# A change to a kernel

A Trainium2 kernel in Tile. Each change is traced through the code before it is run; then its result is given, and at the end why.

## The inputs

From the reference program:

~~~python
D_MODEL = 2048
BATCH = 1
SEQ = 256
DEPTH = 1
CHUNK = 64
D_MIX = D_MODEL
D_CONV = D_MIX // 2
CONV_GROUPS = 16
D_RWKV = D_MIX - D_CONV
RWKV_HEAD = 64
N_RWKV_HEADS = D_RWKV // RWKV_HEAD
CONV_WIDTH = 31
D_DECAY_LORA = 64
D_AAA_LORA = 64
D_GATE_LORA = 160
N_GROUPS = 4
EXPERTS_PER_GROUP = 8
N_EXPERTS = N_GROUPS * EXPERTS_PER_GROUP
TOP_K = 2
D_EXPERT = 512
MOE_BLOCK = 128
RMS_EPS = 1e-6
LN_EPS = 1e-5
GN_EPS = 64e-5
D_IN = 2 * D_CONV + 3 * D_RWKV + D_DECAY_LORA + D_AAA_LORA + D_GATE_LORA
D_SHIFT = D_IN - 2 * D_CONV
kernel_name = 'hybrid_conformer_rwkv7_hmoe_block'
_drawn_inputs = setup_inputs
def setup_inputs(seed: int = 0) -> dict:
    key = jax.random.key(seed)
    ks = jax.random.split(key, 28)
    f32 = jnp.float32
    L = DEPTH
    def nrm(k, shape, scale):
        return jax.random.normal(k, shape, f32) * scale
    return {
        'x': nrm(ks[0], (BATCH, SEQ, D_MODEL), 1.0),
        'norm_mix': 1.0 + nrm(ks[1], (L, D_MODEL), 0.02),
        'w_in': nrm(ks[2], (L, D_MODEL, D_IN), D_MODEL ** -0.5),
        'conv_dw': nrm(ks[3], (L, CONV_WIDTH, D_CONV), CONV_WIDTH ** -0.5),
        'conv_b': nrm(ks[4], (L, D_CONV), 0.02),
        'conv_ln_g': 1.0 + nrm(ks[5], (L, D_CONV), 0.02),
        'conv_ln_b': nrm(ks[6], (L, D_CONV), 0.02),
        'shift_mu': jax.random.uniform(ks[7], (L, D_SHIFT), f32),
        'w0': -1.0 + nrm(ks[8], (L, D_RWKV), 0.5),
        'w_lora_up': nrm(ks[9], (L, D_DECAY_LORA, D_RWKV), 0.1 * D_DECAY_LORA ** -0.5),
        'a0': nrm(ks[10], (L, D_RWKV), 0.5),
        'a_lora_up': nrm(ks[11], (L, D_AAA_LORA, D_RWKV), 0.1 * D_AAA_LORA ** -0.5),
        'g_lora_up': nrm(ks[12], (L, D_GATE_LORA, D_RWKV), D_GATE_LORA ** -0.5),
        'k_k': 0.85 + nrm(ks[13], (L, D_RWKV), 0.05),
        'k_a': 1.0 + nrm(ks[14], (L, D_RWKV), 0.05),
        'r_k': nrm(ks[15], (L, N_RWKV_HEADS, RWKV_HEAD), 0.1),
        'gn_g': 1.0 + nrm(ks[16], (L, D_RWKV), 0.02),
        'gn_b': nrm(ks[17], (L, D_RWKV), 0.02),
        'w_out': nrm(ks[18], (L, D_MIX, D_MODEL), D_MIX ** -0.5),
        'norm_ffn': 1.0 + nrm(ks[19], (L, D_MODEL), 0.02),
        'router_group_w': nrm(ks[20], (L, D_MODEL, N_GROUPS), D_MODEL ** -0.5),
        'router_group_b': nrm(ks[21], (L, N_GROUPS), 0.01),
        'router_expert_w': nrm(ks[22], (L, D_MODEL, N_EXPERTS), D_MODEL ** -0.5),
        'router_expert_b': nrm(ks[23], (L, N_EXPERTS), 0.01),
        'expert_w_gate': nrm(ks[24], (L, N_EXPERTS, D_MODEL, D_EXPERT), D_MODEL ** -0.5),
        'expert_w_up': nrm(ks[25], (L, N_EXPERTS, D_MODEL, D_EXPERT), D_MODEL ** -0.5),
        'expert_w_down': nrm(ks[26], (L, N_EXPERTS, D_EXPERT, D_MODEL), D_EXPERT ** -0.5),
        'norm_final': 1.0 + nrm(ks[27], (D_MODEL,), 0.02),
    }
def setup_inputs(seed=0):
    import zlib
    import numpy as np
    out = dict(_drawn_inputs(seed))
    spreads = {}
    factors = {'conv_ln_b': 2.809,
     'w_lora_up': 5.41,
     'k_k': 10.438,
     'gn_g': 3.181,
     'gn_b': 7.865,
     'router_group_b': 21.486,
     'router_expert_b': 12.391,
     'norm_final': 7.984,
     'conv_b': 2.779,
     'conv_ln_g': 3.537,
     'norm_ffn': 3.079}
    for name, (base, spread) in spreads.items():
        noise = np.random.default_rng([zlib.crc32(name.encode()), seed]).standard_normal(out[name].shape)
        drawn = base * np.exp(spread * noise) if base else spread * noise
        out[name] = __import__('jax').numpy.asarray(drawn.astype(out[name].dtype))
    for name, factor in factors.items():
        out[name] = (out[name] * factor).astype(out[name].dtype)
    return out
~~~

## The kernel

This version passes the check below. Parts that the changes do not touch are left out, as marked.

~~~python
import math
import numpy as np
import concourse.bass as bass
import concourse.tile as tile
import concourse.bacc as bacc
from concourse import mybir
from concourse.bass_utils import run_bass_kernel_spmd
F32 = mybir.dt.float32
F32R = mybir.dt.float32r
F16 = mybir.dt.float16
BF16 = mybir.dt.bfloat16
U8 = mybir.dt.uint8
I32 = mybir.dt.int32
AF = mybir.ActivationFunctionType
OP = mybir.AluOpType
AX = mybir.AxisListType
PSUM = bass.MemoryType.PSUM
D = 2048
T = 256
DC = 1024
NE = 32
CW = 31
LAM = math.exp(-0.5)
CEN = 0.5 * 128 * LAM
O_R, O_K, O_V, O_L = 2 * DC, 3 * DC, 4 * DC, 5 * DC
CAP = 64
NORM = -400
TAPS = -2500
LOW = -1500
GATHER = -24
STARTS = (0, 4, 1, 2, 5, 3, 6)
LORA = ((0, 6), (6, 5), (11, 5))
PSTART = ("l0", "l1", "l2", "l3", "s0", "s1", "s2", "s3", "l4", "l5", "b", *(f"l{k}" for k in range(6, 16)))
TOKENS = ((0, 4), (4, 4), (8, 4), (12, 2), (14, 2))
WSLOT = {4: "ylb", 5: "yla", 6: 0, 7: 1}
RING = 1024
NA, NB, ND, NEX = 6, 6, 3, 1
NXE = 3
CHAIN = 400
QUARTERS = [(512 * i, 512) for i in range(4)]
LAST = QUARTERS[:3] + [(1536, 256), (1792, 256)]
FINAL = [(i, slice(a, b)) for i in range(2) for a, b in ((0, 512), (512, 1024), (1024, 2048))]
def ORDER(A, B, C, D, E):
    return C[0:3] + B + A[0:2] + C[3:] + D + A[2:4] + E + A[4:]
BIG = 65536.0
PC = ["mu_r", "mu_k", "mu_v", "w0", "a0", "k_k", "k_a", "r_k", "gn_g", "gn_b",
      "conv_b", "ln_g", "ln_b"]
PCI = {n: i for i, n in enumerate(PC)}
INPUTS = ["xT", "w_in", "w_out", "pc", "dw", "mul", "nmix", "nffn_c", "wa_up", "g_up1", "g_up2",
          "rw", "rb", "nffn_p", "nfin", "w_lo", "w_outr", "w_gate", "w_up", "w_down"]
def bcast_rows(ap, n):
    return bass.AP(tensor=ap.tensor, offset=ap.offset, ap=[[0, 128], [1, n]])
class Parts:
    def __init__(self, tiles, n):
        self.tiles, self.n = tiles, n
    def __getitem__(self, k):
        n = self.n
        if isinstance(k, slice):
            return self.tiles[k.start // n][:, k.start % n:(k.stop - 1) % n + 1]
        return self.tiles[k // n][:, k % n]
class Block:
    def __init__(self, tc, ins, out, taps=None):
        self.tc = tc
        self.nc = tc.nc
        self.__dict__.update(ins)
        self.out = out
        self.taps = taps or {}
    def tap(self, name, ap):
        if name in self.taps:
            self.nc.gpsimd.dma_start(self.taps[name], ap)
    def first_consts(self):
        nc, P = self.nc, self.cst
        V = nc.vector
        self.ones = self.fcst.tile([128, 128], F32, name="ones")
        V.memset(self.ones, 1.0)
        self.ident = P.tile([128, 128], F32, name="ident")
        V.memset(self.ident, 1.0)
        nc.gpsimd.affine_select(self.ident, self.ident, pattern=[[-1, 128]], compare_op=OP.is_equal, fill=0.0,
                                base=0, channel_multiplier=1)
        col = P.tile([128, 5], F32, name="ccol")
# ... lines 81 to 83 left out
        self.nmix_s = self.fcst.tile([128, 16], F32, name="nmix_s")
        nc.scalar.dma_start(self.nmix_s, self.nmix)
    def const_tiles(self):
        nc, P = self.nc, self.cst
        V, G = nc.vector, nc.gpsimd
        t = lambda shape, dt, name: self.fcst.tile(shape, dt, name=name)
        scr = self.ypool.tile([128, D], F32, tag="mix", name="scr")
        used = 0
        def ts(shape, dt, name):
            nonlocal used
            n = math.prod(shape[1:])
            v = scr[:, used:used + n]
            used += n
            v = v if dt == F32 else v.bitcast(dt)
            return v if len(shape) == 2 else v.rearrange("p (a b) -> p a b", a=shape[1])
        def select(out, pattern, base, cm, op):
            G.affine_select(out, out, pattern=pattern, compare_op=op, fill=0.0, base=base,
                            channel_multiplier=cm)
        ident = self.ident
        self.blk = t([128, 128], F32, "blk")
        blkm = ts([128, 128], F32, "blkm")
# ... lines 105 to 110 left out
        self.cent = t([128, 128], F32, "cent")
        V.tensor_sub(self.cent, ident, blkm)
        f = ts([128, 4, 128], F32, "mkf")
        V.memset(f, 1.0)
        for i in range(4):
            select(f[:, i], [[1, 128]], 0, -1, OP.is_gt if i % 2 == 0 else OP.is_ge)
        self.mkP = t([128, 4, 128], U8, "mkP")
        V.tensor_copy(self.mkP, f)
# ... lines 119 to 127 left out
        G.iota(pp, pattern=[[0, 1]], base=0, channel_multiplier=1)
        V.tensor_tensor(jj2, jj, pp.to_broadcast([128, 128]), op=OP.bitwise_xor)
        xl = ts([128, 128], F32, "xl")
        V.tensor_mul(xl, jj2, low)
# ... lines 132 to 134 left out
        V.tensor_single_scalar(self.mkB1T, xu, 1.0, op=OP.is_equal)
# ... lines 136 to 142 left out
        self.iota64 = P.tile([128, 64], F32, name="iota64")
# ... lines 144 to 149 left out
    def small_loads(self):
        nc, P = self.nc, self.fcst
        q = nc.gpsimd
        def ld(name, shape, src):
            x = P.tile(shape, F32, name=name)
            self.after(q.dma_start(x, src), self.gate_in)
            return x
        self.mul_s = ld("mul_s", [128, 3], self.mul)
        self.pc_s = ld("pc_s", [128, len(PC), 8], self.pc)
        self.dw_s = ld("dw_s", [128, CW, 8], self.dw)
        self.nffnp_s = self.per.tile([128, 16], F32, name="nffnp_s")
        self.after(q.dma_start(self.nffnp_s, self.nffn_p), self.gate_in)
        self.rw_s = ld("rw_s", [128, 16, 36], self.rw)
        self.nffnc_s = ld("nffnc_s", [128, 16], self.nffn_c)
        self.rb_s = ld("rb_s", [128, 36], bcast_rows(self.rb, 36))
        V = nc.vector
        self.omul = P.tile([128, 3], F32, name="omul")
        V.tensor_scalar(self.omul, self.mul_s, -1.0, 1.0, op0=OP.mult, op1=OP.add)
        self.omu = P.tile([128, 3, 8], F32, name="omu")
        V.tensor_scalar(self.omu, self.pc_s[:, 0:3], -1.0, 1.0, op0=OP.mult, op1=OP.add)
        self.hw0 = P.tile([128, 2, 8], F32, name="hw0")
        V.tensor_scalar(self.hw0, self.pc_s[:, PCI["w0"]:PCI["a0"] + 1], 0.5, None, op0=OP.mult)
        V.tensor_scalar(self.dw_s, self.dw_s, 0.5, None, op0=OP.mult)
        self.hka = P.tile([128, 2, 8], F32, name="hka")
        V.tensor_scalar(self.hka[:, 0], self.pc_s[:, PCI["k_a"]], 0.5, None, op0=OP.mult)
        V.tensor_scalar(self.hka[:, 1], self.pc_s[:, PCI["k_a"]], -0.5, 1.0, op0=OP.mult, op1=OP.add)
        self.hgn = P.tile([128, 8], F32, name="hgn")
        V.tensor_scalar(self.hgn, self.pc_s[:, PCI["gn_g"]], -0.5, None, op0=OP.mult)
        self.hln = P.tile([128, 2, 8], F32, name="hln")
        V.tensor_scalar(self.hln, self.pc_s[:, PCI["ln_g"]:PCI["ln_b"] + 1], 0.5, None, op0=OP.mult)
    def after(self, inst, other, sync=True):
        kind = mybir.DependencyClass.Sync if sync else mybir.DependencyClass.NoSync
        self.tc.add_manual_dep(inst.ins, other.ins.name,
                               mybir.DependencyInfo(kind, mybir.DependencyReason.DATA), reason="order")
    def xt(self, k):
        return self.xT_s[k // 8][:, k % 8]
    def pcol(self, name, p):
        return self.pc_s[:, PCI[name], p:p + 1]
    def mm(self, *a, **k):
        self.nc.tensor.matmul(*a, **k)
    def bank(self, pool, shape, tag, **k):
        n = 1
        for s in shape[1:]:
            n *= s
        b = pool.tile([128, 512], F32, tag=tag, name=tag)
        v = b[:, 0:n]
        if len(shape) == 3:
            v = v.rearrange("p (a b) -> p a b", a=shape[1])
        return v
    def chunk(self, src, slot=None):
        n, w = src.shape[1:]
        if isinstance(slot, int):
            c = self.wlast[:, slot]
        else:
            pool, tag = (self.ypool, slot) if slot else (self.ring, "w")
            c = pool.tile([128, 2048], F32, tag=tag, name="w")
        v = c[:, 0:n * w].rearrange("p (a b) -> p a b", a=n)
        self.nc.sync.dma_start(v, src)
        return v
    def split(self, view):
        nc = self.nc
        hi = self.spl.tile([128, 4, 256], F32R, tag="hi", name="hi")
        lo = self.spl.tile([128, 4, 256], F32R, tag="lo", name="lo")
        hi, lo = (t[:, 0:view.shape[1], 0:view.shape[2]] for t in (hi, lo))
        nc.scalar.activation(hi, view, AF.Copy)
        nc.vector.tensor_sub(lo, view, hi.bitcast(F32))
        return hi, lo
    def proj(self, rows, k0, nk, xh, xl, x0, slot=None):
        cols = (0, 128)
        accs = [self.bank(self.pacc, [128, 256], "acc") for _ in cols]
        for b in range(0, nk, 8):
            nb = min(8, nk - b)
            with self.tc.high_priority(offset=2000):
                c = self.chunk(rows[:, k0 + b:k0 + b + nb], slot)
            for g in range(0, nb, 4):
                ng = min(4, nb - g)
                with self.tc.high_priority(offset=2000):
                    hi, lo = self.split(c[:, g:g + ng, :])
                for ci, cc in enumerate(cols):
# ... lines 229 to 236 left out
    def norm_in(self):
        nc = self.nc
        V, A = nc.vector, nc.scalar
        warm = self.tmp.tile([128, 1], F32, tag="t", name="warm")
        A.activation(warm, self.c_rms, AF.Sqrt)
        x = lambda k, n: self.xT_s[k // 8][:, k % 8:k % 8 + n]
        wl = []
        for step in STARTS:
            if step < 4:
                nc.sync.dma_start(x(4 * step, 4), self.xT[step])
            else:
                k, n = LORA[step - 4]
                c = self.chunk(self.w_lo[:, k:k + n])
                wl += [c[:, j] for j in range(n)]
        xn = [self.rwkv_parts(i, F32, "y") for i in range(2)]
        ss = self.bank(self.pmm, [128, 2], "mm")
        la = [self.bank(self.pacc, [128, 288], "acc") for _ in range(2)]
        sqs = []
        for g in range(4):
            for k in range(4 * g, 4 * g + 4):
                V.tensor_scalar(xn[k // 8][k % 8], self.xt(k), self.nmix_s[:, k:k + 1], None, op0=OP.mult)
            sq = self.spl.tile([128, 4, 256], F32, tag="hi" if g % 2 else "lo", name="nsq")
            A.activation(sq, x(4 * g, 4), AF.Square)
            V.tensor_add(sq[:, 0:2], sq[:, 0:2], sq[:, 2:4])
            V.tensor_add(sq[:, 0], sq[:, 0], sq[:, 1])
            sqs.append(sq)
        rs = self.lo.tile([128, 2], F32, name="rs")
        dg = self.tmp.tile([128, 2, 128], F32, tag="t", name="dg")
        rstd = self.bank(self.pmm, [128, 256], "mm")
        last = None
        def ordered(*a, **k):
            nonlocal last
            m = nc.tensor.matmul(*a, **k)
            if last is not None:
                self.after(m, last, sync=False)
            last = m
        for step in PSTART:
            n = int(step[1:] or 0)
            for i in range(2):
                ts = slice(128 * i, 128 * i + 128)
                if step[0] == "l":
                    ordered(la[i], xn[n // 8][n % 8][:, ts], wl[n], start=n == 0, stop=n == 15)
                elif step[0] == "s":
                    ordered(ss[:, i:i + 1], sqs[n][:, 0, ts], self.ones[:, 0:1],
                            start=n + i == 0, stop=n + i == 4)
                else:
                    if i == 0:
                        A.activation(rs, ss, AF.Sqrt, bias=self.c_rms, scale=1.0 / D)
                        self.gate_in = V.reciprocal(rs, rs)
                    V.tensor_scalar(dg[:, i], self.ident, rs[:, i:i + 1], None, op0=OP.mult)
                    ordered(rstd[:, ts], self.ones, dg[:, i], start=True, stop=True)
        yh, yl = (Parts([self.ypool.tile([128, 8, 256], F32R, tag=n + h, name=n + h) for h in "ab"], 8)
                  for n in ("yh", "yl"))
        for g in range(8):
            s = slice(2 * g, 2 * g + 2)
            y = xn[g // 4][2 * (g % 4):2 * (g % 4) + 2]
            V.tensor_mul(y, y, rstd[:, None, :].to_broadcast([128, 2, 256]))
            A.activation(yh[s], y, AF.Copy)
            self.gate_y = V.tensor_sub(yl[s], y, yh[s].bitcast(F32))
        self.yh, self.yl = yh, yl
        self.la, self.rs = la, rs
    def rwkv_parts(self, i, dt, name):
        return Parts([self.mp.tile([128, n, 256], dt, tag=f"m{i}{h}", name=f"{name}{i}{h}")
                      for h, n in (("a", 6), ("b", 2))], 6)
    def w_in_cols(self, c0):
        return self.proj(self.w_in[c0 // 256], 0, 16, self.yh, self.yl, 0)
    def shift(self, ps, mu, omu, out):
        nc = self.nc
        nc.scalar.activation(out, ps, AF.Copy, scale=omu)
        nc.vector.scalar_tensor_tensor(out[:, 1:256], ps[:, 0:255], mu, out[:, 1:256],
                                       op0=OP.mult, op1=OP.add)
    def tt(self, name, shape=(128, 256), dt=F32):
        return self.tmp.tile(list(shape), dt, tag="t", name=name)
    def lg(self, name, shape=(128, 256), dt=F32, bufs=2):
        return self.tmp.tile(list(shape), dt, tag=name, name=name, bufs=bufs)
    def lora(self):
        nc = self.nc
        ps = [self.bank(self.pmm, [128, 256], "mm") for _ in range(3)]
        for i in range(2):
            lt = self.mix[:, 2 * i:2 * i + 2].rearrange("p a b -> p (a b)")[:, 0:288]
            nc.scalar.activation(lt, self.la[i], AF.Copy, scale=self.rs[:, i:i + 1])
            for p, c in zip(ps, (0, 128, 160)):
                nc.tensor.transpose(p[:, 128 * i:128 * i + 128], lt[:, c:c + 128], self.ident)
        T1 = self.lo.tile([128, 256], F32, name="T1")
        G1 = self.lo.tile([128, 256], F32, name="G1")
        G2 = self.lo.tile([128, 256], F32, name="G2")
        for i, (p, t) in enumerate(zip(ps, (T1, G1, G2))):
            self.shift(p, self.mul_s[:, i:i + 1], self.omul[:, i:i + 1], t)
        nc.scalar.activation(T1[0:64], T1[0:64], AF.Tanh)
        for t in (G1, G2):
            nc.scalar.activation(t, t, AF.Tanh, scale=0.5)
            nc.vector.tensor_scalar(t, t, 0.5, 0.5, op0=OP.mult, op1=OP.add)
        self.T1, self.G1, self.G2 = T1, G1, G2
        self.tap("T1", T1)
    def rwkv_decay(self, p):
        nc = self.nc
        V, A = nc.vector, nc.scalar
# ... lines 334 to 341 left out
        sw = self.tt("sw")
        A.activation(sw, zw, AF.Tanh, bias=self.hw0[:, 0, p:p + 1], scale=0.5)
        av = self.lg("av")
        A.activation(av, za, AF.Tanh, bias=self.hw0[:, 1, p:p + 1], scale=0.5)
        c = self.tt("c")
        for j in range(2):
# ... lines 348 to 351 left out
        A.activation(Ph[:, :, 1:129], c.rearrange("p (a b) -> p a b", a=2), AF.Exp, bias=self.c_cen,
                     scale=-0.5 * LAM)
        ncen = self.ncen
        Pi = self.tt("Pi")
        A.activation(Pi, c, AF.Exp, bias=ncen, scale=0.5 * LAM)
        scl = self.lg("scl", (128, 1))
        A.activation(scl, c[:, 127:128], AF.Exp, scale=-0.5 * LAM)
        s.update(p=p, cs=cs, Ph=Ph, Pi=Pi, av=av, scl=scl)
        return s
    def rwkv_k(self, s, kps):
        nc = self.nc
        V, A, p = nc.vector, nc.scalar, s["p"]
# ... lines 364 to 366 left out
        sq = self.tt("sq")
        A.activation(sq, ks, AF.Square, scale=self.pcol("k_k", p))
        ss = self.bank(self.pmm, [128, 256], "mm")
        self.mm(ss, self.blk, sq, start=True, stop=True)
# ... lines 371 to 379 left out
        AR = self.lg("AR", (128, 2, 2, 128))
# ... lines 381 to 383 left out
        V.scalar_tensor_tensor(bt, av, 1.0, kk, op0=OP.add, op1=OP.mult)
        V.scalar_tensor_tensor(bt, bt, -0.25, Pi, op0=OP.mult, op1=OP.mult)
        A.activation(av, av, AF.Identity, scale=self.hka[:, 0, p:p + 1], bias=self.hka[:, 1, p:p + 1])
        V.tensor_mul(ks, ks, av)
        kt = self.lg("kt")
# ... lines 389 to 392 left out
        V, p, AR, Ph = nc.vector, s["p"], s["AR"], s["Ph"]
# ... lines 394 to 404 left out
        V, p = self.nc.vector, s["p"]
# ... lines 406 to 416 left out
    def rwkv_mats(self, s):
        nc = self.nc
        V, A = nc.vector, nc.scalar
        MB, DT1 = self.MB[s["p"] % 2], self.DT1[s["p"] % 2]
# ... lines 421 to 433 left out
        at = self.inv.tile([128, 4, 128], F16, tag="at", name="at", bufs=2)
        A.activation(at, MB[:, :, 0:128], AF.Copy)
        s.update(MB=MB, at=at)
# ... lines 437 to 439 left out
        s["D1"] = self.inv.tile([128, 4, 128], F16, tag="dd", name="dd", bufs=3)
# ... lines 441 to 448 left out
    def rwkv_inv(self, s):
        nc = self.nc
        V, A = nc.vector, nc.scalar
        at, MB = s["at"], s["MB"]
        dd, dt = s["D1"], self.DT1[s["p"] % 2]
        b4 = lambda m: m[:, None, :].to_broadcast([128, 4, 128])
        inv = lambda tag, dt_, bufs: self.inv.tile([128, 4, 128], dt_, tag=tag, name=tag, bufs=bufs)
# ... lines 456 to 504 left out
    def own(self, ps, stride):
        t = ps.rearrange("p a b -> p (a b)")
        return bass.AP(tensor=t.tensor, offset=t.offset, ap=[t.ap[0], [stride, 2], [1, 64]])
    def rwkv_out(self, s):
        nc = self.nc
        V, A = nc.vector, nc.scalar
        p = s["p"]
        TT, MB, tl, AR = s["TT"], s["MB"], s["tl"], s["AR"]
# ... lines 513 to 518 left out
        X = self.lg("X", (128, 2, 128))
# ... lines 520 to 522 left out
        for c in range(2):
# ... lines 524 to 530 left out
            U = self.lg("U", (128, 128))
            for h in range(2):
                A.activation(U[:, hs[h]], u[:, h, hs[h]], AF.Copy)
            if c == 0:
                sp = self.bank(self.pmm, [128, 128], "mm")
                self.mm(sp, tl[:, 2], U, start=True, stop=False)
                self.mm(sp, tl[:, 3], tl[:, 0], start=False, stop=True)
                for h in range(2):
                    A.activation(S1[hs[h], hs[h]], sp[hs[h], hs[h]], AF.Copy, scale=s["scl"][hs[h]])
            y = self.bank(self.pmm, [128, 128], "mm")
            if c == 1:
                self.mm(y, S1, AR[:, 1, 1, :], start=True, stop=False)
            for k in range(2):
                for h in range(2):
                    lhs = (U if k == 0 else tl[:, c])[:, hs[h]]
                    o = 128 if k == 0 else 384
                    self.mm(y[hs[h]], lhs, MB[:, 2 * h + c, o:o + 128],
                            start=k == 0 and c == 0, stop=k == 1)
            A.activation(ys[:, 128 * c:128 * c + 128], y, AF.Copy)
        if p == 0:
            self.tap("ys", ys)
# ... lines 552 to 556 left out
        y2 = self.tt("y2")
        A.activation(y2, yc, AF.Square, scale=0.125)
        var = self.bank(self.pmm, [128, 256], "mm")
        self.mm(var, self.blk, y2, start=True, stop=True)
        sd = self.tt("sd")
        A.activation(sd, var, AF.Abs_reciprocal_sqrt, bias=self.c_gn)
        V.tensor_mul(ys, yc, sd)
        A.activation(sd, sd, AF.Square)
        V.scalar_tensor_tensor(sd, var, self.c_gn, sd, op0=OP.add, op1=OP.mult)
        V.scalar_tensor_tensor(ys, sd, -3.0, ys, op0=OP.add, op1=OP.mult)
        A.activation(ys, ys, AF.Identity, scale=self.hgn[:, p:p + 1], bias=self.pcol("gn_b", p))
        V.tensor_add(ys, ys, s["bv"])
        g = self.bank(self.pmm, [128, 256], "mm")
# ... lines 570 to 572 left out
        self.hilo(ys, self.mr[0][p], self.mr[1][p])
        self.tap(f"mix{p}", ys)
    def conv_gate(self, j, gate):
        sg = self.lg("sg")
        self.nc.scalar.activation(sg, gate, AF.Tanh, scale=0.5)
        return sg
    def conv_taps(self, js, vals, sgs):
        V = self.nc.vector
        for j, val, sg in zip(js, vals, sgs):
            V.scalar_tensor_tensor(self.UP[j % 2][:, CW - 1:], sg, 1.0, val, op0=OP.add, op1=OP.mult)
        for w in range(CW):
            for j in js:
                c, u, d = self.mix[:, j], self.UP[j % 2][:, w:w + 256], self.dw_s[:, w, j:j + 1]
                if w == 0:
                    self.nc.scalar.activation(c, u, AF.Identity, scale=d, bias=self.pcol("conv_b", j))
                else:
                    V.scalar_tensor_tensor(c, u, d, c, op0=OP.mult, op1=OP.add)
    def conv_norm(self):
        nc = self.nc
        V, A = nc.vector, nc.scalar
        mean = self.bank(self.pcn, [128, 256], "cn")
        for j in range(8):
            self.mm(mean, self.ones, self.mix[:, j], start=j == 0, stop=j == 7)
        var = self.bank(self.pcn, [128, 256], "cn")
        for j in range(8):
            V.scalar_tensor_tensor(self.mix[:, j], mean, -1.0 / DC, self.mix[:, j], op0=OP.mult, op1=OP.add)
            d2 = self.lg("sg")
            A.activation(d2, self.mix[:, j], AF.Square)
            self.mm(var, self.ones, d2, start=j == 0, stop=j == 7)
        rstd = self.ypool.tile([128, 256], F32, tag="yha", name="lnr")
        A.activation(rstd, var, AF.Sqrt, bias=self.c_ln, scale=1.0 / DC)
        V.reciprocal(rstd, rstd)
        for j in range(8):
            c = self.mix[:, j]
            V.tensor_mul(c, c, rstd)
            sg = self.lg("sg")
            A.activation(sg, c, AF.Tanh, scale=self.hln[:, 0, j:j + 1], bias=self.hln[:, 1, j:j + 1])
            A.activation(c, c, AF.Identity, scale=self.hln[:, 0, j:j + 1], bias=self.hln[:, 1, j:j + 1])
            V.scalar_tensor_tensor(c, sg, 1.0, c, op0=OP.add, op1=OP.mult)
    def hilo(self, src, hi, lo):
        self.nc.scalar.activation(hi, src, AF.Copy)
        self.nc.vector.tensor_sub(lo, src, hi.bitcast(F32))
    def start(self):
        tc = self.tc
        with tc.high_priority(offset=100000):
            self.first_consts()
            self.norm_in()
        self.rwkv_tiles()
        with tc.issue_after(self.gate_y.ins):
            self.small_loads()
        self.const_tiles()
    def rwkv_tiles(self):
        G = self.nc.gpsimd
        st = self.inv
        self.MB = [st.tile([128, 4, 512], F32, name=f"MB{i}", bufs=1) for i in range(2)]
        self.S1 = [st.tile([128, 128], F32, name=f"S1{i}", bufs=1) for i in range(2)]
        self.UP = [st.tile([128, CW - 1 + 256], F32, name=f"UP{i}", bufs=1) for i in range(2)]
        self.EP = {b: st.tile([128, 4, 128], F16, name=f"EP{b}", bufs=1) for b in (2, 4, 8, 16, 32, 64)}
        self.id16 = st.tile([128, 1, 128], F16, name="id16", bufs=1)
        self.DT1 = [st.tile([128, 4, 128], F16, name=f"DT1{i}", bufs=1) for i in range(2)]
        for i in range(2):
            G.memset(self.MB[i], 0.0)
            G.memset(self.S1[i], 0.0)
            G.memset(self.UP[i][:, 0:CW - 1], 0.0)
    def front(self):
        tc, nc = self.tc, self.nc
        self.mix = self.ypool.tile([128, 8, 256], F32, tag="mix", name="mix")
        self.mr = [self.rwkv_parts(i, F32R, "mr") for i in range(2)]
        V = nc.vector
        V.tensor_copy(self.id16[:, 0], self.ident)
        for i in range(2):
            V.tensor_scalar(self.MB[i][:, :, 0:128], self.ident[:, None, :].to_broadcast([128, 4, 128]), -1.0, None,
                            op0=OP.mult)
        for e in [*self.DT1, *self.EP.values()]:
            nc.scalar.activation(e, self.ident[:, None, :].to_broadcast([128, 4, 128]), AF.Copy)
        self.lora()
        for step in ("c0", "r0", "c1", "r1", "c2", "r2", "c3", "n", "r3"):
            d = int(step[1:] or 0)
            if step[0] == "r":
                self.rwkv_duo(d)
            elif step[0] == "c":
                self.conv_duo(d)
            else:
                with tc.high_priority(offset=NORM):
                    self.conv_norm()
        for kt in range(16):
            nc.gpsimd.tensor_scalar(self.rw_s[:, kt], self.rw_s[:, kt], self.nffnc_s[:, kt:kt + 1], None,
                                    op0=OP.mult)
    def mix_out(self):
        m = self.ap.tile([128, 2, 8, 256], F32R, tag="vt", name="m")
        self.mh, self.ml = ([m[:, i, j] for j in range(8)] for i in range(2))
        self.w_out_pass(8, 6, *self.mr, 0)
        for j in range(8):
            self.hilo(self.mix[:, j], self.mh[j], self.ml[j])
        self.tap("mix", self.mix)
        self.w_out_pass(0, 8, self.mh, self.ml, 0, WSLOT)
        with self.tc.high_priority(offset=2000):
            self.load_rest()
    def rwkv_duo(self, d):
# ... lines 672 to 679 left out
        for i in range(2):
            self.rwkv_v(ss[i], ps[i])
        with self.tc.high_priority(offset=CHAIN):
            for s in ss:
                self.rwkv_mats(s)
# ... lines 685 to 688 left out
    def conv_duo(self, d):
        ps = self.w_in_cols(DC + 256 * d)
        sg = [self.conv_gate(2 * d + i, ps[i]) for i in range(2)]
        ps = self.w_in_cols(256 * d)
        with self.tc.high_priority(offset=TAPS):
            self.conv_taps((2 * d, 2 * d + 1), ps, sg)
    def w_out_pass(self, k0, nk, xh, xl, x0, slots={}):
        for b in range(8):
            ps = self.proj(self.w_out[b], k0, nk, xh, xl, x0, slots.get(b))
            for i in range(2):
                h = self.xt(2 * b + i)
                self.nc.vector.tensor_add(h, h, ps[i])
    def load_rest(self):
        self.wrest = []
        for k in range(2):
            c = self.ring.tile([128, 2048], F32, tag="w", name="w")
            self.nc.sync.dma_start(c, self.w_outr[128 * k:128 * k + 128])
            self.wrest.append(c)
    def rest_block(self, b):
        accs = [self.bank(self.pacc, [128, 256], "acc") for _ in range(2)]
        cs = slice(256 * b, 256 * b + 256)
        hi, lo = (t[:, b % 3] for t in self.wsp)
        with self.tc.high_priority(offset=2000):
            for k in range(2):
                self.nc.scalar.activation(hi[:, k], self.wrest[k][:, cs], AF.Copy)
                self.nc.vector.tensor_sub(lo[:, k], self.wrest[k][:, cs], hi[:, k].bitcast(F32))
        for i in range(2):
            c = slice(128 * i, 128 * i + 128)
            for k in range(2):
                for w, x in ((hi, 0), (hi, 1), (lo, 0)):
                    self.mm(accs[i], w[:, k, c], self.mr[x][6 + k], start=k == 0 and w is hi and x == 0,
                            stop=k == 1 and w is lo)
        return accs
    def w_out_rest(self):
        nc = self.nc
        V, A = nc.vector, nc.scalar
        self.wsp = [self.mp.tile([128, 3, 2, 256], F32R, tag=t, name=t) for t in ("m0a", "m1a")]
        self.acc = self.ap.tile([128, 2, D], F32, tag="acc", name="acc")
        self.vt = self.ap.tile([128, 2, 16, 128], F32, tag="vt", name="vt")
        self.lt = self.bank(self.pcn, [128, 2, 36], "cn")
        self.sqs = self.per.tile([128, 2, len(TOKENS)], F32, name="sqs")
        self.rstd = self.per.tile([128, 2], F32, name="rstd")
        def stats(b):
            for i in range(2):
                ts = slice(128 * i, 128 * i + 128)
                for n in (2 * b, 2 * b + 1):
                    self.mm(self.lt[:, i], self.xt(n)[:, ts], self.rw_s[:, n], start=n == 0 and i == 0,
                            stop=n == 15 and i == 1)
        for b in range(8):
            ps = self.rest_block(b)
            with self.tc.high_priority(offset=500):
                for i in range(2):
                    h = self.xt(2 * b + i)
                    V.tensor_add(h, h, ps[i])
            if b == 3:
# ... lines 744 to 767 left out
    def route(self):
        nc = self.nc
        V, A = nc.vector, nc.scalar
        rt = lambda name, shape, dt=F32, tag=None: self.rt.tile([128] + shape, dt, name=name, tag=tag or name)
        rstd = self.rstd
        V.tensor_reduce(rstd, self.sqs, axis=AX.X, op=OP.add)
        A.activation(rstd, rstd, AF.Sqrt, bias=self.c_rms, scale=1.0 / D)
        V.reciprocal(rstd, rstd)
        L = rt("L", [2, 36])
# ... lines 777 to 812 left out
        pos = self.per.tile([128, 2, 32], F32, name="pos")
# ... lines 814 to 818 left out
    def route_weights(self, pg):
        nc = self.nc
        V, A = nc.vector, nc.scalar
        rt = lambda name, shape, dt=F32, tag=None: self.rt.tile([128] + shape, dt, name=name, tag=tag or name)
# ... lines 823 to 827 left out
        V.tensor_reduce(ps, pe, axis=AX.X, op=OP.add)
# ... lines 829 to 833 left out
        V.tensor_scalar(dn, e2, 1.0, None, op0=OP.add)
# ... lines 835 to 837 left out
        W = self.per.tile([128, 2, 4, 8], F32, name="W")
# ... lines 839 to 850 left out
        self.ovf = self.per.tile([1, 1], F32, name="ovf")
        V.tensor_reduce(self.ovf, mt[0:1, :], axis=AX.X, op=OP.max)
        self.ovi = self.per.tile([1, 1], I32, name="ovi")
        V.tensor_copy(self.ovi, self.ovf)
    def slot_map(self, wk, cols, scale, tag="S"):
        S = wk.tile([128, 2, 128], F32, tag=tag, name="S", bufs=2 if tag == "hid" else None)
        for i in range(2):
            for j in range(2):
                c = cols[j]
                self.mapped = self.nc.vector.tensor_scalar(S[:, i, 64 * j:64 * j + 64], self.iota64, self.pos[:, i, c:c + 1],
                                                           scale(i, c), op0=OP.is_equal, op1=OP.mult)
        return S
    def token_map(self, wk, cols):
        return self.slot_map(wk, cols, lambda i, c: self.rstd[:, i:i + 1])
    def gate_map(self, wk, pg, cols):
        V = self.nc.vector
        S = self.slot_map(wk, cols, lambda i, c: self.W[:, i, c:c + 1], "hid")
        ps = self.bank(pg, [128, 2, 128], "gt")
        for i in range(2):
            self.nc.tensor.transpose(ps[:, i], S[:, i], self.ident)
        flat = ps.rearrange("p a b -> p (a b)")
        gate = wk.tile([128, 1], F32, tag="gate", name="gate", bufs=2)
        V.tensor_reduce(gate, flat, axis=AX.X, op=OP.add)
        ST = wk.tile([128, 2, 128], F32R, tag="ST", name="ST")
        V.tensor_single_scalar(ST.rearrange("p a b -> p (a b)"), flat, 0.0, op=OP.is_gt)
        return gate, ST
    def gather(self, wk, pg, S, g, n=4):
        xe = wk.tile([128, 4, 128], F32, tag="xe", name="xe", bufs=NXE)
        for a in range(0, 4, n):
            k0 = 4 * g + a
            ps = self.bank(pg, [128, n, 128], "gt")
            for j in range(n):
                for i in range(2):
                    self.mm(ps[:, j], self.vt[:, i, k0 + j, :], S[:, i], start=i == 0, stop=i == 1)
            self.nc.vector.tensor_mul(xe[:, a:a + n], ps,
                                      self.nffnp_s[:, k0:k0 + n, None].to_broadcast([128, n, 128]))
        return xe
    def pair(self, wk, pg, py, pgu, load, cols, xe, S, nxt=None, mid=None, late=(), **down):
        gu = self.up_banks(pgu)
        nx = []
        for g in range(4):
            if g >= len(xe):
                xe.append(self.gather(wk, pg, S, g))
            self.expert_up(gu, xe[g], load, g)
            if g == 0:
                for f in late:
                    f()
                if len(xe) == 3:
                    xe.append(self.gather(wk, pg, S, 3))
        if mid is not None:
            mid()
        gate, ST = self.gate_map(wk, pg, cols)
        if nxt is not None:
            S = self.token_map(wk, nxt)
            nx.append(self.gather(wk, pg, S, 0))
        hT = self.hidden(wk, pg, *gu)
        def more(g):
            if nxt is not None:
                nx.append(self.gather(wk, pg, S, g))
        more(1)
        hT = hT()
        more(2)
        late = self.expert_down(wk, py, hT, gate, ST, load, **down)
        return nx, S, late
    def up_banks(self, pgu):
        return self.bank(pgu, [128, 512], "g"), self.bank(pgu, [128, 512], "u")
    def expert_up(self, gu, xe, load, g):
        for which, ps in enumerate(gu):
            cs = [load(which, j, g) for j in range(2)]
            for a in range(4):
                for j in range(2):
                    js = slice(64 * j, 64 * j + 64)
                    self.mm(ps[js], xe[:, a, js], cs[j][:, a, :], start=g + a == 0, stop=g + a == 6)
    def hidden(self, wk, pg, gp, up):
        nc = self.nc
        V, A = nc.vector, nc.scalar
        sg = wk.tile([128, 512], F32, tag="s", name="sg")
        A.activation(sg, gp, AF.Silu)
        hids = []
        for f in range(0, 4, 2):
            hid = wk.tile([128, 2, 128], F32, tag="hid", name="hid", bufs=2)
            V.tensor_mul(hid, *(t.rearrange("s (p f) -> s f p", f=4)[:, f:f + 2] for t in (sg, up)))
            hids.append(hid)
        def rest():
            ps = self.bank(pg, [128, 4, 128], "gt")
            for f in range(4):
                nc.tensor.transpose(ps[:, f], hids[f // 2][:, f % 2], self.ident)
            hT = wk.tile([128, 4, 128], F32, tag="s", name="hT")
            A.activation(hT, ps, AF.Copy)
            return hT
        return rest
    def expert_down(self, wk, py, hT, gate, ST, load, pieces=QUARTERS, after=None, behind=1):
        nc = self.nc
        V, A = nc.vector, nc.scalar
        if after is not None:
            A.activation(self.fs1[:, 0:1], hT[:, 0, 0:1], AF.Sqrt, bias=self.c_rms, scale=0.0)
        todo = []
        def combine(c0, w, yh, yl):
            for i in range(2):
                cb = self.bank(py, [128, w], "cb")
                self.mm(cb, ST[:, i], yh, start=True, stop=False)
                self.mm(cb, ST[:, i], yl, start=False, stop=True)
                a = self.acc[:, i, c0:c0 + w]
                V.tensor_add(a, a, cb)
            if after is not None:
                after(c0, w)
        for c0, w in pieces:
# ... lines 958 to 963 left out
            yh = wk.tile([128, 512], F32R, tag="yh", name="yh", bufs=2)[:, 0:w]
            yl = wk.tile([128, 512], F32R, tag="yl", name="yl")[:, 0:w]
            A.activation(yh, yp, AF.Copy, scale=gate)
            V.scalar_tensor_tensor(yl, yp, gate, yh.bitcast(F32), op0=OP.mult, op1=OP.subtract)
            todo.append(lambda a=(c0, w, yh, yl): combine(*a))
            if len(todo) > behind:
                todo.pop(0)()
        return todo
    def wsrc(self, which, e, q):
        if which < 2:
            w = (self.w_gate, self.w_up)[which][e]
            return w.rearrange("(p a) f -> p a f", a=16)[:, 4 * q:4 * q + 4, :]
        c0, n = q
        return self.w_down[e, c0 // 512][:, :, c0 % 512:c0 % 512 + n]
    def expert_chunk(self, rings, which, e, q):
        r = rings[self.nchunk % len(rings)]
        self.nchunk += 1
        return self.fetch(r[0].tile([128, 2048], F32, tag=r[1], name="w"), which, e, q)
    def fetch(self, c, which, e, q):
        src = self.wsrc(which, e, q)
        v = c[:, 0:4 * src.shape[2]].rearrange("p (a b) -> p a b", a=4)
        self.nc.sync.dma_start(v, src)
        return v
    def final_tiles(self):
        nfb, *self.fin = (self.ring.tile([128, D], F32, tag="w", name=n) for n in ("nfb", "fin0", "fin1"))
        self.nfr = self.fin[0][0:1, :]
        self.nc.gpsimd.dma_start(self.nfr, self.nfin)
        self.one_row = self.fin[1][0:1, 0:128]
        self.nc.vector.memset(self.one_row, 1.0)
        self.nfb = nfb
        self.fs1 = self.per.tile([128, 2], F32, name="fs1")
        self.fss = self.per.tile([128, 2, len(LAST)], F32, name="fss")
    def final_gain(self, pg):
        for c0, w in QUARTERS:
            ps = self.bank(pg, [128, w], "gt")
            self.mm(ps, self.one_row, self.nfr[:, c0:c0 + w], start=True, stop=True)
            self.nc.scalar.activation(self.nfb[:, c0:c0 + w], ps, AF.Copy)
    def final_part(self, c0, w):
        k = [c for c, _ in LAST].index(c0)
        cs = slice(c0, c0 + w)
        for i in range(2):
            self.nc.scalar.activation(self.fin[i][:, cs], self.acc[:, i, cs], AF.Square,
                                      accum_out=self.fss[:, i, k:k + 1])
            self.nc.vector.tensor_mul(self.fin[i][:, cs], self.acc[:, i, cs], self.nfb[:, cs])
    def final_norm(self):
        V, A = self.nc.vector, self.nc.scalar
        s1 = self.fs1
        V.tensor_reduce(s1, self.fss, axis=AX.X, op=OP.add)
        A.activation(s1, s1, AF.Sqrt, bias=self.c_rms, scale=1.0 / D)
        V.reciprocal(s1, s1)
        for i, c in FINAL:
            o = self.fin[i][:, c]
            V.tensor_scalar(o, o, s1[:, i:i + 1], None, op0=OP.mult)
            self.nc.sync.dma_start(self.out[128 * i:128 * i + 128, c], o)
    def overflow(self):
        tc, nc = self.tc, self.nc
        V = nc.vector
        rv = nc.values_load(self.ovi[0:1, 0:1], min_val=0, max_val=255)
        with tc.If(rv >= CAP):
            with tc.tile_pool(name="ov", bufs=1) as wk, \
                    tc.tile_pool(name="ovg", bufs=1, space=PSUM) as pg, \
                    tc.tile_pool(name="ovy", bufs=1, space=PSUM) as py:
                V.tensor_scalar(self.pos, self.pos, -float(CAP), None, op0=OP.add)
                with tc.For_i(0, T // CAP - 1, 1):
                    with tc.For_i(0, NE // 2, 1) as pr:
                        def load(which, j, q):
                            c = wk.tile([128, 2048], F32, tag="ow", name="ow", bufs=4)
                            return self.fetch(c, which, pr * 2 + j, q)
                        S = self.token_map(wk, (0, 1))
                        xe = [self.gather(wk, pg, S, g) for g in range(2)]
# ... lines 1034 to 1036 left out
                        for t in (self.pos, self.W):
                            r = wk.tile([128, 2, 32], F32, tag="rot", name="rot")
# ... lines 1039 to 1045 left out
    def run(self):
        tc, nc = self.tc, self.nc
        from contextlib import ExitStack
        P = lambda name, bufs, side="left", **k: tc.tile_pool(name=name, bufs=bufs, side=side,
                                                              reuse_waits="tile", **k)
        with ExitStack() as top:
            E = top.enter_context
            self.cst = E(P("cst", 1))
            self.per = E(P("per", 1))
            self.ring = E(P("ringA", NA))
            self.nchunk = 0
            self.xT_s = [self.ring.tile([128, 8, 256], F32, tag="w", name="xT_s") for _ in range(2)]
            with P("yp", 1, "right") as self.ypool:
                with ExitStack() as fw, ExitStack() as pf:
                    F = fw.enter_context
# ... lines 1061 to 1067 left out
                    with ExitStack() as rk:
                        R = rk.enter_context
                        self.lo = R(P("lo", 1, "right"))
                        self.tmp = R(P("tmp", 8, "right"))
                        self.inv = R(P("inv", 1, "right"))
                        self.start()
# ... lines 1074 to 1076 left out
                    self.wlast = self.ap.tile([128, 2, 2048], F32, tag="acc", name="wlast")
# ... lines 1078 to 1083 left out
                with ExitStack() as ex:
                    X = ex.enter_context
# ... lines 1086 to 1090 left out
                    B = [(rb, f"b{i}") for i in range(NB)]
                    Ds = [(rd, f"d{i}") for i in range(ND)]
                    Es = [(re, f"e{i}") for i in range(NEX)]
                    C = [(self.ypool, n) for n in ("yhb", "yha", "mix", "ylb", "yla")]
                    A = [(self.ring, "w")] * NA
                    rings = ORDER(A, B, C, Ds, Es)
                    S = self.token_map(wk, (0, 1))
                    mapped = self.mapped
                    def weights():
                        with tc.issue_after(mapped.ins):
                            self.route_weights(pg)
                    with tc.manual_schedule(engines={mybir.EngineType.PE}):
                        xe = [self.gather(wk, pg, S, 0, 2)]
                        late = ()
                        for pr in range(NE // 2):
                            load = lambda w, j, q: self.expert_chunk(rings, w, 2 * pr + j, q)
                            last = pr + 1 == NE // 2
                            if last:
                                rings = [r for r in rings if r[0] is not self.ring]
                                self.final_tiles()
                                late = [*late, lambda: self.final_gain(pg)]
                            xe, S, late = self.pair(wk, pg, py, pgu, load, (2 * pr, 2 * pr + 1), xe, S,
                                                    None if last else (2 * pr + 2, 2 * pr + 3),
                                                    None if pr else weights, late,
                                                    **(dict(pieces=LAST, after=self.final_part) if last else {}))
                        for f in late:
                            f()
                    self.final_norm()
            self.overflow()
def pack(inputs):
    g = {k: np.asarray(v) for k, v in inputs.items()}
    f = {}
# ... lines 1123 to 1155 left out
def kernel(**inputs):
    arrays = pack(inputs)
    nc = bacc.Bacc("TRN2", target_bir_lowering=False, num_devices=1, dynamic_dma_scratch_size=RING)
    ins = {n: nc.dram_tensor(f"in_{n}_dram", a.shape, mybir.dt.from_np(a.dtype), kind="ExternalInput").ap()
           for n, a in arrays.items()}
    out = nc.dram_tensor("out_0_dram", (T, D), F32, kind="ExternalOutput").ap()
    with tile.TileContext(nc) as tc:
        Block(tc, ins, out).run()
    nc.compile()
    r = run_bass_kernel_spmd(nc, [{f"in_{n}_dram": a for n, a in arrays.items()}], core_ids=[0])
    return r.results[0]["out_0_dram"].reshape(1, T, D)
~~~

## The check

Each version is built for the chip and then run in the instruction-level simulator with its race detector on. The run must end, and the outputs must be finite and agree with the reference within bounds. A version can fail by a data race, a semaphore race, a deadlock, NaN or inf, wrong values, a read of memory that it has not written, or a refusal by the build. The simulator fills memory that was never written with NaN and refuses most reads of bytes that still belong to an earlier tile. Tile gives a tile its slot at its first write; tiles of one tag take their slots in the order in which the code first writes them, while other ready work may be reordered; a deadlock over slots is found when the kernel is built. The race detector takes semaphore waits and drains, with what follows from them, as order. Queue order serves between TensorE's matmuls and transposes, except in the row-tile case below; on another engine it does not order a compute instruction's write after an earlier compute instruction's read, whatever the distance. It also counts as data races, when nothing orders them, two engines on one PSUM bank and 32-partition quadrant, reads included; two matmuls from different row tiles of one tiling mode into one bank and quadrant; and two Pool instructions in which different Q7 cores both read or both write the same 16 partitions, the cores being counted from each operand's start partition. A wait on an engine's compute instruction covers its earlier compute instructions. Most reads of SBUF or PSUM bytes last written under another tensor's name are refused, padding included.

## Change 1, to the kernel above

~~~diff
--- before.py
+++ after.py
@@ -28,9 +28,9 @@
 TAPS = -2500
 LOW = -1500
 GATHER = -24
-STARTS = (0, 4, 1, 2, 5, 3, 6)
+STARTS = (0, 4, 1, 2, 3, 5, 6)
 LORA = ((0, 6), (6, 5), (11, 5))
-PSTART = ("l0", "l1", "l2", "l3", "s0", "s1", "s2", "s3", "l4", "l5", "b", *(f"l{k}" for k in range(6, 16)))
+PSTART = (*(f"l{k}" for k in range(6)), "s0", "s1", "s2", "s3", "l6", "b", *(f"l{k}" for k in range(7, 16)))
 TOKENS = ((0, 4), (4, 4), (8, 4), (12, 2), (14, 2))
 WSLOT = {4: "ylb", 5: "yla", 6: 0, 7: 1}
 RING = 1024
@@ -253,10 +253,14 @@
         la = [self.bank(self.pacc, [128, 288], "acc") for _ in range(2)]
         sqs = []
         for g in range(4):
-            for k in range(4 * g, 4 * g + 4):
-                V.tensor_scalar(xn[k // 8][k % 8], self.xt(k), self.nmix_s[:, k:k + 1], None, op0=OP.mult)
             sq = self.spl.tile([128, 4, 256], F32, tag="hi" if g % 2 else "lo", name="nsq")
             A.activation(sq, x(4 * g, 4), AF.Square)
+            for k in range(4 * g, 4 * g + 4):
+                o, c = xn[k // 8][k % 8], self.nmix_s[:, k:k + 1]
+                if k % 4 < 2:
+                    V.tensor_scalar(o, self.xt(k), c, None, op0=OP.mult)
+                else:
+                    A.activation(o, self.xt(k), AF.Copy, scale=c)
             V.tensor_add(sq[:, 0:2], sq[:, 0:2], sq[:, 2:4])
             V.tensor_add(sq[:, 0], sq[:, 0], sq[:, 1])
             sqs.append(sq)
@@ -287,11 +291,12 @@
                     ordered(rstd[:, ts], self.ones, dg[:, i], start=True, stop=True)
         yh, yl = (Parts([self.ypool.tile([128, 8, 256], F32R, tag=n + h, name=n + h) for h in "ab"], 8)
                   for n in ("yh", "yl"))
+        tmp = self.ypool.tile([128, 4, 2, 256], F32, tag="mix", name="ytmp")
         for g in range(8):
             s = slice(2 * g, 2 * g + 2)
-            y = xn[g // 4][2 * (g % 4):2 * (g % 4) + 2]
-            V.tensor_mul(y, y, rstd[:, None, :].to_broadcast([128, 2, 256]))
-            A.activation(yh[s], y, AF.Copy)
+            y = tmp[:, g % 4]
+            V.tensor_mul(y, xn[g // 4][2 * (g % 4):2 * (g % 4) + 2], rstd[:, None, :].to_broadcast([128, 2, 256]))
+            self.gate_h = A.activation(yh[s], y, AF.Copy)
             self.gate_y = V.tensor_sub(yl[s], y, yh[s].bitcast(F32))
         self.yh, self.yl = yh, yl
         self.la, self.rs = la, rs
@@ -620,7 +625,7 @@
         self.rwkv_tiles()
         with tc.issue_after(self.gate_y.ins):
             self.small_loads()
-        self.const_tiles()
+            self.const_tiles()
     def rwkv_tiles(self):
         G = self.nc.gpsimd
         st = self.inv
@@ -639,12 +644,13 @@
         self.mix = self.ypool.tile([128, 8, 256], F32, tag="mix", name="mix")
         self.mr = [self.rwkv_parts(i, F32R, "mr") for i in range(2)]
         V = nc.vector
-        V.tensor_copy(self.id16[:, 0], self.ident)
-        for i in range(2):
-            V.tensor_scalar(self.MB[i][:, :, 0:128], self.ident[:, None, :].to_broadcast([128, 4, 128]), -1.0, None,
-                            op0=OP.mult)
-        for e in [*self.DT1, *self.EP.values()]:
-            nc.scalar.activation(e, self.ident[:, None, :].to_broadcast([128, 4, 128]), AF.Copy)
+        with tc.issue_after(self.gate_y.ins), tc.issue_after(self.gate_h.ins):
+            V.tensor_copy(self.id16[:, 0], self.ident)
+            for i in range(2):
+                V.tensor_scalar(self.MB[i][:, :, 0:128], self.ident[:, None, :].to_broadcast([128, 4, 128]), -1.0, None,
+                                op0=OP.mult)
+            for e in [*self.DT1, *self.EP.values()]:
+                nc.scalar.activation(e, self.ident[:, None, :].to_broadcast([128, 4, 128]), AF.Copy)
         self.lora()
         for step in ("c0", "r0", "c1", "r1", "c2", "r2", "c3", "n", "r3"):
             d = int(step[1:] or 0)
@@ -976,16 +982,19 @@
         c0, n = q
         return self.w_down[e, c0 // 512][:, :, c0 % 512:c0 % 512 + n]
     def expert_chunk(self, rings, which, e, q):
-        r = rings[self.nchunk % len(rings)]
+        return self.fetch(self.slot(rings, "w"), which, e, q)
+    def slot(self, rings, name):
+        pool, tag = rings[self.nchunk % len(rings)]
+        assert name == "w" or tag[0] in "bdw"
         self.nchunk += 1
-        return self.fetch(r[0].tile([128, 2048], F32, tag=r[1], name="w"), which, e, q)
+        return pool.tile([128, 2048], F32, tag=tag, name=name)
     def fetch(self, c, which, e, q):
         src = self.wsrc(which, e, q)
         v = c[:, 0:4 * src.shape[2]].rearrange("p (a b) -> p a b", a=4)
         self.nc.sync.dma_start(v, src)
         return v
-    def final_tiles(self):
-        nfb, *self.fin = (self.ring.tile([128, D], F32, tag="w", name=n) for n in ("nfb", "fin0", "fin1"))
+    def final_tiles(self, rings):
+        nfb, *self.fin = (self.slot(rings, n)[:, 0:D] for n in ("nfb", "fin0", "fin1"))
         self.nfr = self.fin[0][0:1, :]
         self.nc.gpsimd.dma_start(self.nfr, self.nfin)
         self.one_row = self.fin[1][0:1, 0:128]
@@ -1106,8 +1115,10 @@
                             load = lambda w, j, q: self.expert_chunk(rings, w, 2 * pr + j, q)
                             last = pr + 1 == NE // 2
                             if last:
-                                rings = [r for r in rings if r[0] is not self.ring]
-                                self.final_tiles()
+                                k = self.nchunk % len(rings)
+                                self.final_tiles(rings)
+                                rings = (rings[k:] + rings[:k])[3:]
+                                self.nchunk = 0
                                 late = [*late, lambda: self.final_gain(pg)]
                             xe, S, late = self.pair(wk, pg, py, pgu, load, (2 * pr, 2 * pr + 1), xe, S,
                                                     None if last else (2 * pr + 2, 2 * pr + 3),
~~~

### Trace

1. The diff in order.
   - `STARTS` loads x part 3 before the second LORA chunk. `PSTART` moves l4 and l5 ahead of s0 to s3, and l6 ahead of b.
   - `norm_in`: `sq` comes first, and half of the `xn` columns move to ScalarE.
   - `norm_in`: a new tile `ytmp` (ypool tag "mix") holds the scaled y, and a new handle `gate_h` is kept.
   - `start`: `const_tiles` moves inside `issue_after(self.gate_y.ins)`.
   - `front`: the id16, MB, DT1 and EP fills move inside two nested `issue_after` blocks.
   - `expert_chunk` is split into `slot` and `fetch`. `final_tiles` takes three ring slots instead of ring A tiles, and the last pair's `rings` is rotated.

2. `STARTS`. Does `wl` keep its order? Steps above 3 still come as 4, 5, 6, so `LORA[0..2]` append columns 0-5, 6-10, 11-15. First writes of tag "w" are xT_s[0] (step 0), chunk 0, xT_s[1] (step 2, k=8), chunk 1, chunk 2. That is five tiles on six slots, in the old order.

3. `PSTART`. Every l0..l15 appears once: 0-5, 6, 7-15. `la[i]` starts at n=0 and stops at 15. `ss` starts at `n + i == 0` (s0, i=0), which clears the bank's bits, so s0 with i=1 overwrites its own column. It stops at n+i=4, which is s3 with i=1, the last. The two `la` banks, `ss` and `rstd` are separate full-bank tiles, so no `start` clears another tile's bits.
   Could l6 before b deadlock? l6 waits for chunk 1 and xn[6]. Neither depends on `rs`, `dg` or `rstd`. The NoSync chain is forward only and closes without a cycle.

4. `xn` on two engines. k%4 of 0 and 1 go to VectorE; 2 and 3 go to ScalarE as `A.activation(o, self.xt(k), AF.Copy, scale=c)`. A [128,1] scale with `AF.Copy` is legal: ScalarE takes per-partition pointer scales, and `shift` uses the same form with `omu`. k=2,3 write m0a columns 2 and 3; k=6,7 write m0b columns 0 and 1; k=14,15 write m1b. Together all 16 columns are written before the matmul that reads each. `nmix_s` is loaded in `first_consts` before this code, and Tile derives the wait for the second reader.
   `sq` keeps its tags: four tiles, two "hi" and two "lo", as before. The adds still follow the Square.

5. `ytmp`. The shape is 4·2·256 = 2048 floats, 8 KiB, equal to the existing "mix" tiles `scr` ([128, D]) and `mix` ([128,8,256]), so there is no growth.
   - Trip g=0: y = tmp[:,0], xn[0][0:2].
   - g=3: xn[0][6:8] resolves to tiles[1][:, 0:2].
   - g=4: tmp[:,0] again. Its WAR against the g=0 activation and subtract is a tracked tile dependency.
   - g=7: tmp[:,3], xn[1][6:8].

   Each y is written in full before `yh` and `yl` read it. The multiply takes one PSUM input, `rstd`, which is allowed.
   Was the in-place scaling of `xn` needed later? `xn` is a local whose remaining readers are the l matmuls on unscaled values. `lora` applies `rs` to `la`. Dropping the overwrite removes a WAR and loses no value.

6. Can the one-slot "mix" tag deadlock? Code order of first writes is ytmp (norm_in), scr (const_tiles), mix (`lt` in lora). ytmp is released after gate_y. scr's VectorE writers now also carry an edge after gate_y, which agrees with the slot order. Does `norm_in` need anything from `const_tiles`? Its constants are `ones`, `ident`, `c_rms` and `nmix_s`. The first two and the last are printed in `first_consts`; c_rms is on left-out lines, but the code reads it in `norm_in` before `const_tiles` is traced in both versions. So nothing in norm_in waits on scr.

7. `front` fills. gate_y is a VectorE instruction and gate_h a ScalarE one; `issue_after` binds only instructions on the same engine, so each block picks its own set. Both gates are traced earlier, so the edges run forward. Readers of id16, MB, DT1 and EP are in the rwkv code, after them. The GpSimd memset of MB before VectorE's rewrite of columns 0:128 is still a tracked WAW.

8. Ring arithmetic. A, B, C, Ds, Es hold 6+6+5+3+1 = 21. ORDER gives index 0-2 yhb, yha, mix; 3-8 b0-b5; 9-10 w; 11-12 ylb, yla; 13-15 d0-d2; 16-17 w; 18 e0; 19-20 w.
   A pair loads 2·2·4 = 16 up chunks. Down is on left-out lines; `wsrc` takes one expert and one piece, which suggests 2·4 = 8, so 24 per pair. 15·24 = 360 and 360 mod 21 = 3. The three slots are b0, b1, b2, and the assert `tag[0] in "bdw"` holds.
   `rings` becomes (rings[3:]+rings[:3])[3:], 18 entries starting at b3 and ending at mix. b0 to b2 are absent, so no later weight load claims them. The `load` lambda reads `rings` at call time and sees the new list.

9. Do the final tiles wait on something later? b0's last user is chunk 339, pair 14's fourth up chunk (336 is its first). Its matmuls precede the last pair in the PE order. The DMA into `nfr` (b1), the memset of `one_row` (b2) and the copies into `nfb` (b0) wait only for reads already issued. The 26 last loads (16 + 5·2) wrap 18 slots after earlier chunks are consumed. No cycle appears.
   `fin` columns: `final_part` writes every column over LAST (512·3 + 256·2 = 2048) before `final_norm` reads them. `nfr` and `one_row` are read by `final_gain` in `late` after g=0, well ahead of `final_part`.

10. Lifetime. Formerly nfb and fin lay in `self.ring`, open in `top`. Now they lie in `rb`, whose opening is left out. `final_norm` is inside `with ExitStack() as ex`, so its use is covered. `overflow` follows that block, and its tail is left out: if it uses `fin`, it needs `rb` still open. The assert admits b, d and w and shuts out e and the ypool tags, which fits a choice of pools that stay open. No printed line shows a use after a close.

11. Weighing. Steps 2 to 9 yield no fault. The riskiest printed access is the write of ytmp in the one-slot "mix" tag, closed by the agreeing order ytmp, scr, mix. The residual doubt is step 10, on unseen lines. The forecast is that the version passes.

Verdict before the run: it passes the check (chance of passing: 77 in 100).

### Result

The version passed the check.

## Why change 1 passed

A near version deadlocked:

~~~text
DeadlockException: Deadlock detected!
Tile w_11065 (needed by I-11066, InstDMACopy from kernel.py::994) is waiting for a slot of tag 'b0' of pool 'ringB' (bufs=1); all of that tag's slots are held by nfb_10886.
Tile w_11067 (needed by I-11068, InstDMACopy from kernel.py::994) is waiting for a slot of tag 'b1' of pool 'ringB' (bufs=1); all of that tag's slots are held by fin0_10887.
Tile w_11094 (needed by I-11095, InstDMACopy from kernel.py::994) is waiting for a slot of tag 'b2' of pool 'ringB' (bufs=1); all of that tag's slots are held by fin1_10888.
If the tiles on a line above must be live at the same time, raise bufs= for their tag or give some of them another tag.
[cut]
~~~

From that version to this one:

~~~diff
--- before.py
+++ after.py
@@ -1116,5 +1116,8 @@
                             last = pr + 1 == NE // 2
                             if last:
+                                k = self.nchunk % len(rings)
                                 self.final_tiles(rings)
+                                rings = (rings[k:] + rings[:k])[3:]
+                                self.nchunk = 0
                                 late = [*late, lambda: self.final_gain(pg)]
                             xe, S, late = self.pair(wk, pg, py, pgu, load, (2 * pr, 2 * pr + 1), xe, S,
~~~

The weak spot is `nfb`, `fin0` and `fin1` taking slots from the ring that still feeds weights. Fifteen pairs of 24 chunks (16 up by the printed loops, 8 down inferred from `QUARTERS` and `wsrc`) give 360, and 360 mod 21 is 3. `final_tiles(rings)` therefore takes the entries b0, b1 and b2. The message confirms this: it names those three tags as held by nfb, fin0 and fin1.

`final_part` and `final_norm` use these tiles up to the end. The last pair issues 16 + 10 = 26 loads. Without the added lines, 18 loads go to other entries and the 19th to 21st return to b0, b1 and b2, each with bufs=1. Those are down-projection chunks. The tiles holding the slots are released only after work that needs those chunks, so the wait is a cycle. The message shows exactly three w tiles waiting on those tags.

`rings = (rings[k:] + rings[:k])[3:]` with `self.nchunk = 0` leaves 18 entries, b3 through mix, so all 26 loads avoid the held slots. The eight that wrap reuse slots of chunks already consumed by matmuls.

The deciding rule, that a tile waits until its tag's slot is released, comes from the message and the stated check.

On a chip. No chip run of this version is shown, and a pass in the simulator leaves that open.

The trace in hindsight. The forecast was right. Step 8 decided it: 360 mod 21 = 3, and b0 to b2 are absent from the 18 remaining entries. Step 9 added the release side: chunk 339 is b0's previous user, and 26 loads run over 18 slots. The near version's message confirms the three tags. The down count in step 8 rested on left-out lines of `expert_down`; b0 to b2 in the message fit it. Step 10 left open whether `ringB` is still open for later use, and step 6 took `c_rms` from left-out lines; the pass settles both for the check.

To carry over. When long-lived tiles are moved into a rotating ring of one-buffer tags, compute which entries they take and check that every load issued after that and needed before their last use skips those entries.
